# A change to a kernel

A Trainium2 kernel in Tile. Each change is traced through the code before it is run; then its result is given, and at the end why.

## The inputs

From the reference program:

~~~python
D_MODEL = 1024
BATCH = 1
SEQ = 512
DEPTH = 1
DEC_BATCH = 1
DEC_SEQ = 2048
PAST_LEN = 128
POOL_WINDOWS = (2, 4, 8, 16)
POOL_GROUPS = len(POOL_WINDOWS)
POOL_WIDTH = D_MODEL // 2
POOL_GROUP_DIM = POOL_WIDTH // POOL_GROUPS
N_HEADS = 8
QK_NOPE_DIM = 64
QK_ROPE_DIM = 32
QK_HEAD_DIM = QK_NOPE_DIM + QK_ROPE_DIM
V_HEAD_DIM = 64
Q_LORA_RANK = 256
KV_LORA_RANK = 128
ATTN_WIDTH = N_HEADS * V_HEAD_DIM
MIX_WIDTH = POOL_WIDTH + ATTN_WIDTH
IN_PROJ_WIDTH = POOL_WIDTH + Q_LORA_RANK + KV_LORA_RANK + QK_ROPE_DIM
Q_BLOCK = 128
ROPE_THETA = 10000.0
D_FF = 2816
CONV_WIDTH = 3
EPS = 1e-6
kernel_name = 'hymba_pool_mla_convffn_encoder'
_drawn_inputs = setup_inputs
def setup_inputs(seed: int = 0) -> dict:
    key = jax.random.key(seed)
    ks = jax.random.split(key, 20)
    f32 = jnp.float32
    def normal(k, shape, scale):
        return jax.random.normal(k, shape, f32) * scale
    def gain(k, shape):
        return 1.0 + 0.02 * jax.random.normal(k, shape, f32)
    return {
        'x_prompt': normal(ks[0], (BATCH, SEQ, D_MODEL), 1.0),
        'x_sample': normal(ks[1], (DEC_BATCH, DEC_SEQ, D_MODEL), 1.0),
        'norm_mix_g': gain(ks[2], (DEPTH, D_MODEL)),
        'w_in': normal(ks[3], (DEPTH, D_MODEL, IN_PROJ_WIDTH), D_MODEL ** -0.5),
        'q_norm_g': gain(ks[4], (DEPTH, Q_LORA_RANK)),
        'w_uq': normal(ks[5], (DEPTH, Q_LORA_RANK, N_HEADS * QK_HEAD_DIM), Q_LORA_RANK ** -0.5),
        'kv_norm_g': gain(ks[6], (DEPTH, KV_LORA_RANK)),
        'w_ukv': normal(ks[7], (DEPTH, KV_LORA_RANK, N_HEADS * (QK_NOPE_DIM + V_HEAD_DIM)), KV_LORA_RANK ** -0.5),
        'w_pool': normal(ks[8], (DEPTH, POOL_GROUPS, POOL_GROUP_DIM, POOL_GROUP_DIM), POOL_GROUP_DIM ** -0.5),
        'pool_scale': gain(ks[9], (DEPTH, POOL_WIDTH)),
        'w_out': normal(ks[10], (DEPTH, MIX_WIDTH, D_MODEL), MIX_WIDTH ** -0.5),
        'norm_ffn_g': gain(ks[11], (DEPTH, D_MODEL)),
        'w_up': normal(ks[12], (DEPTH, D_MODEL, 2 * D_FF), D_MODEL ** -0.5),
        'conv_w': normal(ks[13], (DEPTH, CONV_WIDTH, 2 * D_FF), CONV_WIDTH ** -0.5),
        'conv_b': normal(ks[14], (DEPTH, 2 * D_FF), 0.02),
        'w_down': normal(ks[15], (DEPTH, D_FF, D_MODEL), D_FF ** -0.5),
        'final_norm_g': gain(ks[16], (D_MODEL,)),
    }
def setup_inputs(seed=0):
    import zlib
    import numpy as np
    out = dict(_drawn_inputs(seed))
    spreads = {}
    factors = {'norm_mix_g': 4.712,
     'q_norm_g': 8.0,
     'kv_norm_g': 8.0,
     'pool_scale': 4.962,
     'norm_ffn_g': 13.149,
     'conv_b': 13.503,
     'final_norm_g': 8.164}
    for name, (base, spread) in spreads.items():
        noise = np.random.default_rng([zlib.crc32(name.encode()), seed]).standard_normal(out[name].shape)
        drawn = base * np.exp(spread * noise) if base else spread * noise
        out[name] = jnp.asarray(drawn.astype(out[name].dtype))
    for name, factor in factors.items():
        out[name] = (out[name] * factor).astype(out[name].dtype)
    return out
~~~

## The kernel

This version passes the check below. Parts that the changes do not touch are left out, as marked.

~~~python
import math
from contextlib import ExitStack
import numpy as np
import concourse.bass as bass
import concourse.tile as tile
from concourse import bass_isa, mybir
from concourse.masks import make_identity
from concourse._compat import with_exitstack
F16 = mybir.dt.float16
F32 = mybir.dt.float32
F32R = mybir.dt.float32r
I32 = mybir.dt.int32
AF = mybir.ActivationFunctionType
ALU = mybir.AluOpType
AX = mybir.AxisListType
PSUM = bass.MemoryType.PSUM
DRAM = bass.MemoryType.DRAM
P = 128
D = 1024
KT = D // P
POOL_W = 512
QL = 256
KVL = 128
RD = 32
HR = RD // 2
ND = 64
QKD = ND + RD
H = 8
ZW = POOL_W + QL + KVL + RD
LATW = ZW - POOL_W
EPS = 1e-6
WINDOWS = (2, 4, 8, 16)
HALO = 8
CT = 256
NT = CT // P
LN_SHIFT = math.log(2.0 ** 14)
SCORE_SCALE = 1.0 / math.sqrt(QKD)
VW = 130
def pow2(e):
    return float(2.0 ** e)
@with_exitstack
def encoder(ctx, tc, ins, outs, seq_names=("x_prompt", "x_sample")):
# ... lines 43 to 48 left out
        seqs.append(dict(x=ins[name][0], y=out[0], S=s, base=base, name=name))
        base += s
    NTOK = base
    DFF = ins["w_down"].shape[1]
    NF = DFF // P
    cpool = ctx.enter_context(tc.tile_pool(name="const", bufs=1))
    dram = ctx.enter_context(tc.tile_pool(name="dram", bufs=1, space=DRAM))
    def tp(name, bufs, side="left", **kw):
        return tc.tile_pool(name=name, bufs=bufs, side=side, reuse_waits="tile", **kw)
    def small(shape, name, dt=F32, p=cpool, **kw):
        return p.tile(shape, dt, name=name, **kw)
    ident = small([P, P], "ident")
# ... lines 61 to 67 left out
    def pow2_scale(m, k, p=cpool, bufs=None):
# ... lines 69 to 75 left out
        c = p.tile([P, n], F32, name=f"p2c{i}", tag=tags[0], bufs=bufs)
        s = p.tile([P, n], F32, name=f"p2s{i}", tag=tags[1], bufs=bufs)
        inv = p.tile([P, n], F32, name=f"p2i{i}", tag=tags[2], bufs=bufs)
# ... lines 79 to 84 left out
    def mul(name, a, b, k=1.0, p=cpool):
        o = p.tile(list(a.shape), F32, name=name)
        if b.shape[-1] == 1:
            dve.tensor_scalar(out=o, in0=a, scalar1=b[:, 0:1], scalar2=k, op0=ALU.mult, op1=ALU.mult)
        else:
            dve.scalar_tensor_tensor(out=o, in0=a, scalar=k, in1=b, op0=ALU.mult, op1=ALU.mult)
        return o
    def recip(name, a, k=1.0, p=cpool):
        o = p.tile(list(a.shape), F32, name=name)
        if k != 1.0:
            dve.tensor_scalar(out=o, in0=a, scalar1=1.0 / k, scalar2=None, op0=ALU.mult)
            dve.reciprocal(o, o)
        else:
            dve.reciprocal(o, a)
        return o
    def split(hi, lo, src, scale=1.0):
        splits((hi, lo, src, scale))
    def splits(*parts):
        for hi, _, src, scale in parts:
            if isinstance(scale, float):
                act.activation(hi, src, AF.Copy, scale=scale)
            else:
                act.activation(hi, src, AF.Identity, scale=scale)
        for hi, lo, src, scale in parts:
            if isinstance(scale, float) and scale == 1.0:
                dve.tensor_tensor(out=lo, in0=src, in1=hi, op=ALU.subtract)
            else:
                dve.scalar_tensor_tensor(out=lo, in0=src, scalar=scale, in1=hi, op0=ALU.mult, op1=ALU.subtract)
    def scale_in_place(src, scale):
        dve.tensor_scalar(out=src, in0=src, scalar1=scale, scalar2=None, op0=ALU.mult)
    def split_by_pool(hi, lo, src, scale):
        if scale is not None:
            scale_in_place(src, scale)
        act.activation(hi, src, AF.Copy)
        pool.tensor_tensor(out=lo, in0=src, in1=hi, op=ALU.subtract)
    def rsqrt_steps(p, t, name):
        n = t.shape[-1]
        r = p.tile([P, n], F32, name=f"r_{name}", tag=f"rs_r{n}")
        pool.tensor_tensor(out=r, in0=t, in1=neg_half[:, :n], op=ALU.pow)
        yield r
        a = p.tile([P, n], F32, name=f"ra_{name}", tag=f"rs_a{n}")
        dve.tensor_tensor(out=a, in0=r, in1=r, op=ALU.mult)
        dve.scalar_tensor_tensor(out=a, in0=a, scalar=-0.5, in1=t, op0=ALU.mult, op1=ALU.mult)
        dve.scalar_tensor_tensor(out=r, in0=a, scalar=1.5, in1=r, op0=ALU.add, op1=ALU.mult)
        yield r
    def rsqrt_newton(p, t, name, mid=None):
        steps = rsqrt_steps(p, t, name)
        next(steps)
        if mid:
            mid()
        return next(steps)
    for s in seqs:
        S = s["S"]
        n = s["name"]
        s["qn"] = dram.tile([P, 2, 4, S], F16, name=f"qn_{n}")
        s["qr"] = dram.tile([P, 2, 2, S], F16, name=f"qr_{n}")
        s["kn"] = dram.tile([P, 2, 4, S], F16, name=f"kn_{n}")
        s["kr"] = dram.tile([RD, 2, S], F16, name=f"kr_{n}")
        s["mp"] = dram.tile([P, 2, 4, S], F16, name=f"mp_{n}")
        s["ma"] = dram.tile([S, 512], F32, name=f"ma_{n}")
        s["x1"] = dram.tile([S, D], F32, name=f"x1_{n}")
        s["h2"] = dram.tile([S, 2 * D], F16, name=f"h2_{n}")
    THREE = ((0, 0), (0, 1), (1, 0))
# ... lines 148 to 150 left out
    V = vpool.tile([P, NTOK // P, H, VW], F16, name="V")
# ... lines 152 to 154 left out
    def load_head(s, h):
        S = s["S"]
        i = 0 if s is seqs[0] else 1
        kt = kq[i].tile([QKD, 2, S], F16, name=f"K_{s['base']}_{h}", tag="K")
        qt = kq[i].tile([QKD, 2, S], F16, name=f"Q_{s['base']}_{h}", tag="Q")
# ... lines 160 to 174 left out
    NC = len(chunks)
    with tp("wA", 1) as wA, tp("pA", 2) as pA, tc.manual_schedule():
        rope_row = wA.tile([P, max(s["S"] for s in seqs) // P, 2 * 16], F32, name="rope_row")
        w_in_s = wA.tile([P, KT, 2, ZW], F16, name="w_in_s")
        w_uq_s = wA.tile([P, 2, 2, 768], F16, name="w_uq_s")
        w_k_s = wA.tile([P, 2, 512], F16, name="w_k_s")
        w_v_s = wA.tile([P, 2, 512], F16, name="w_v_s")
        w_pl_s = wA.tile([P, 4, 2, P], F16, name="w_pl_s")
        gs = small([P, 19], "gs")
        edge = wA.tile([P, 4, 2 * HALO], F32, name="edge")
        def load_x(k):
# ... lines 186 to 189 left out
            ch["xt"] = pA.tile([P, NT, D], F32, name=f"x_{ch['id']}", tag="xt")
# ... lines 191 to 195 left out
            ch["rc"] = pA.tile([P, 2, CT], F32, name=f"rc_{ch['id']}", tag="rc", bufs=3)
            if k > 0:
                nc.sync.dma_start(ch["rc"], ins["rope_col"][:, :, a0:a0 + CT])
        def norm_sq(p, src, name, xn, steps=None):
            ssq = p.tile([P, NT], F32, name=f"ssq_{name}", tag="ssq")
            for t in range(NT):
                if steps:
                    next(steps)
                if xn is src:
                    junk = p.tile([P, D], F32, name=f"junk_{name}{t}", tag="junk", bufs=1)
                else:
                    junk = xn[:, t, :]
                act.activation(junk, src[:, t, :], AF.Square, accum_out=ssq[:, t:t + 1])
            return ssq
        def norm_ap(*a):
            for _ in norm_steps(*a):
                pass
# ... lines 213 to 225 left out
        def norm_rows(p, src, name, xn):
            norm_ap(p, src, name, xn, norm_sq(p, src, name, xn))
        def norm_T(ps, xn, hT, name, kp, g0):
            tpt = ps.tile([P, 2, CT], F32, name=f"tp_{name}{kp}", tag="mm" if ps is psM else "tp")
            for j in range(2):
                k = 2 * kp + j
                for t in range(NT):
                    pe.transpose(tpt[:, j, t * P:(t + 1) * P], xn[:, t, k * P:(k + 1) * P], ident)
            splits(*((hT[:, k, 0, :], hT[:, k, 1, :], tpt[:, k % 2, :], gs[:, g0 + k:g0 + k + 1])
                     for k in (2 * kp, 2 * kp + 1)))
# ... lines 236 to 243 left out
        w_lat_r = rawL.tile([P, KT, LATW], F32, name="w_lat_r")
        w_up_r = rawU.tile([P, KT, POOL_W], F32, name="w_up_r")
        w_uq_r = raw.tile([P, 2, H * QKD], F32, name="w_uq_r")
        w_ukv_r = raw.tile([P, H, 2, 64], F32, name="w_ukv_r")
        w_pl_r = raw.tile([P, 4, P], F32, name="w_pl_r")
        grow = raw.tile([23, P], F32, name="grow")
        crow = raw.tile([2 * NF, 4, P], F32, name="crow")
        am = raw.tile([P, 16], F32, name="am")
        amp = raw.tile([P, 8], F32, name="amp")
# ... lines 253 to 274 left out
        load_x(2)
        def amax(col, src, axis=AX.X, dst=None):
            d = am if dst is None else dst
            dve.tensor_reduce(d[:, col:col + 1], src, axis=axis, op=ALU.max, apply_absolute_value=True)
        def all_max(a, b):
            pool.partition_all_reduce(amr[:, a:b], am[:, a:b], channels=P, reduce_op=bass_isa.ReduceOp.max)
        gps = psL.tile([P, LATW], F32, name="gps", tag="lat")
        pe.transpose(gps[:, :23], grow, ident[:23, :23])
        def s1a(k):
            if k < NC:
                norm_rows(pA, chunks[k]["xt"], chunks[k]["id"], chunks[k]["xt"])
# ... lines 286 to 289 left out
        def w_lat_max(k):
            amax(k, w_lat_r[:, 2 * k:2 * k + 2, :], AX.XY, dst=amp)
# ... lines 292 to 306 left out
        def s1b(k, kp):
            if k >= NC:
                return
            ch = chunks[k]
            if kp == 0:
                ch["hT"] = pA.tile([P, KT, 2, CT], F16, name=f"hT_{ch['id']}", tag="hT")
            norm_T(psM if k <= 1 else psA, ch["xt"], ch["hT"], ch["id"], kp, 0)
        sw, _ = pow2_scale(amr[:, 4:5], 15)
        def split_lat(k):
            split(w_in_s[:, k, 0, POOL_W:ZW], w_in_s[:, k, 1, POOL_W:ZW], w_lat_r[:, k, :], sw[:, 0:1])
        def splits_lat():
            for kp in range(4):
                s1b(0, kp)
                split_lat(2 * kp)
                split_lat(2 * kp + 1)
                if kp in (2, 3):
                    yield
# ... lines 324 to 334 left out
        def lat(k, ts, hook=None):
            ch = chunks[k]
            hT = ch["hT"]
            if ts[0] == 0:
                ch["ssq2"] = pA.tile([P, NT * 2], F32, name=f"ssq2_{ch['id']}", tag="ssq2")
                ch["kr"] = pA.tile([P, NT, RD], F32, name=f"kr_{ch['id']}", tag="kr")
                ch["lps"] = []
            for t in ts:
                if k == 1:
                    lp = psM.tile([P, 512], F32, name=f"lp_{ch['id']}{t}", tag="mm")[:, 0:LATW]
                else:
                    lp = psL.tile([P, LATW], F32, name=f"lp_{ch['id']}{t}", tag="lat")
# ... lines 347 to 354 left out
            for t in ts:
                lp = ch["lps"][t]
                for j, (c0, c1) in enumerate(((0, QL), (QL, QL + KVL))):
                    junk = pA.tile([P, D], F32, name=f"junkl_{ch['id']}{t}{j}", tag="junk", bufs=1)
# ... lines 359 to 362 left out
        def lat_norm(k):
# ... lines 364 to 369 left out
            latn = pA.tile([P, NT, QL + KVL], F32, name=f"latn_{id_}", tag="latn")
# ... lines 371 to 376 left out
            krr = pA.tile([P, NT, RD], F32, name=f"krr_{id_}", tag="krr")
            kt_ = pA.tile([P, NT, RD], F32, name=f"kt_{id_}", tag="krt")
# ... lines 379 to 387 left out
        def split_up(a, b):
            for k in range(a, b):
                hi, lo = (w_in_s[:, k, i, 0:POOL_W] for i in range(2))
                if k % 2:
                    split_by_pool(hi, lo, w_up_r[:, k, :], None)
                else:
                    split(hi, lo, w_up_r[:, k, :], swu[:, 0:1])
# ... lines 395 to 407 left out
        cps = psA.tile([P, 512], F32, name="cps", tag="tp")[:, 0:8 * NF].rearrange("p (k f) -> p k f", k=4)
# ... lines 409 to 427 left out
        def upool(k, m):
            ch = chunks[k]
            if m == 0:
                ch["u"] = pA2.tile([P, 4, CT + 2 * HALO], F32, name=f"u_{ch['id']}", tag="u")
            u = ch["u"]
            mp, j = divmod(m, 2)
            if j == 0:
                ch["ups"] = psM.tile([P, 2, CT], F32, name=f"ups_{ch['id']}{mp}", tag="mm")
# ... lines 436 to 444 left out
        def lat_T(k, part):
            ch = chunks[k]
            id_, latn, s, a0 = ch["id"], ch["latn"], ch["s"], ch["a0"]
            if part == 0:
                ch["lT"] = pA2.tile([P, 3, 2, CT], F16, name=f"lT_{id_}", tag="lT", bufs=2)
            lT = ch["lT"]
            t_ = psA.tile([P, 2, CT], F32, name=f"tl_{id_}{part}", tag="tp")
# ... lines 452 to 457 left out
            krT = pA2.tile([RD, 2, CT], F16, name=f"krT_{id_}", tag="krT", bufs=1)
# ... lines 459 to 464 left out
        def keys_values(k, part):
            ch = chunks[k]
            id_, lT, s, a0 = ch["id"], ch["lT"], ch["s"], ch["a0"]
            if part == 0:
                ks = pA2.tile([P, 2, 4, CT], F16, name=f"ks_{id_}", tag="ks", bufs=1)
                for mp in range(2):
                    kps = psM.tile([P, 2, CT], F32, name=f"kps_{id_}{mp}", tag="mm")
# ... lines 472 to 479 left out
            for t in range(NT):
                vps = psM.tile([P, 512], F32, name=f"vps_{id_}{t}", tag="mm")
# ... lines 482 to 485 left out
        def queries(k):
            ch = chunks[k]
            id_, lT, s, a0 = ch["id"], ch["lT"], ch["s"], ch["a0"]
            qs = pA2.tile([P, 2, 4, CT], F16, name=f"qs_{id_}", tag="qs", bufs=1)
            qrs = pA2.tile([P, 2, 2, CT], F16, name=f"qrs_{id_}", tag="qrs", bufs=1)
            def qmm(c0, nm):
                qps = psM.tile([P, 2, CT], F32, name=f"qps_{nm}", tag="mm")
                for j in range(2):
                    n = 0
                    for kk in range(2):
                        for a, b in THREE:
                            pe.matmul(qps[:, j, :], w_uq_s[:, kk, a, c0 + j * P:c0 + (j + 1) * P], lT[:, kk, b, :],
                                      start=n == 0, stop=n == 5)
                            n += 1
                return qps
            qa = pA2.tile([P, 2, CT], F32, name=f"qa_{id_}", tag="qa", bufs=1)
            qb = pA2.tile([P, 2, CT], F32, name=f"qb_{id_}", tag="qb", bufs=1)
# ... lines 503 to 514 left out
        def pool_sums(k, u, eng):
            ch = chunks[k]
            c, last, id_ = ch["c"], ch["last"], ch["id"]
            W = CT + 2 * HALO
            bufs_ = [pA2.tile([P, 4, W], F32, name=f"s{id_}_{j}", tag=f"s{j}", bufs=1) for j in range(2)]
# ... lines 520 to 534 left out
            for cond, a, e in ((c == 0, 0, 0), (last, CT - HALO, HALO)):
                if cond:
                    for j in range(2):
                        tmp = pA2.tile([P, 2, HALO], F32, name=f"e{id_}_{j}_{e}", tag="edget", bufs=4)
# ... lines 539 to 549 left out
            pls = pA2.tile([P, 2, 4, CT], F16, name=f"pls_{id_}", tag="pls", bufs=1)
# ... lines 551 to 554 left out
        def pool_mix(k):
            ch = chunks[k]
            id_, s, a0, pls = ch["id"], ch["s"], ch["a0"], ch["pls"]
            ms = pA2.tile([P, 2, 4, CT], F16, name=f"ms_{id_}", tag="ms", bufs=1)
            for gp in range(2):
                mps = psM.tile([P, 2, CT], F32, name=f"mps_{id_}_{gp}", tag="mm")
                for j in range(2):
                    g = 2 * gp + j
                    for i, (a, b) in enumerate(THREE):
                        pe.matmul(mps[:, j, :], w_pl_s[:, g, a, :], pls[:, b, g, :], start=i == 0, stop=i == 2)
                split(ms[:, 0, 2 * gp:2 * gp + 2, :], ms[:, 1, 2 * gp:2 * gp + 2, :], mps, pow2(-22))
            nc.sync.dma_start(s["mp"][:, :, :, a0:a0 + CT], ms)
# ... lines 567 to 581 left out
        def sums(n=99):
            for _ in range(n):
                if cur_sum[0] is None:
                    if not to_sum:
                        return
                    x = to_sum.pop(0)
                    cur_sum[0] = (x, pool_sums(x, chunks[x]["u"], pool if x in (0, 1, NC - 1) else dve))
                x, g = cur_sum[0]
                if next(g, 1) == 1:
                    cur_sum[0] = None
                    to_mix.append(x)
                    return
        def mix():
            while to_mix:
                pool_mix(to_mix.pop(0))
# ... lines 597 to 623 left out
        def split_uq(k):
            src = uq_v[:, k]
            hi, lo = (w_uq_s[:, k, i, :] for i in range(2))
            split(v(hi, 0, 512, ND), v(lo, 0, 512, ND), src[:, :, 0:ND], swq[:, 0:1])
            splits(*((v(hi, c, c + P, HR), v(lo, c, c + P, HR), src[:, :, r:r + HR], swqb[:, 0:1])
                     for c, r in ((512, ND), (512 + P, ND + HR))))
# ... lines 630 to 727 left out
    w_o = wC.tile([P, 9, D], F32, name="w_o")
    iswo = wC.tile([P, 1], F32, name="iswo")
    f2 = wC.tile([P, 8], F32, name="f2")
    def w_o_part(m, part):
        return w_o[:, m, part * 512:part * 512 + 512].bitcast(F16)
    def prep_w_out(raw):
        am2 = raw.tile([P, 17], F32, name="am2", bufs=1)
# ... lines 735 to 750 left out
        amr2 = raw.tile([P, 1], F32, name="amr2", bufs=1)
# ... lines 752 to 759 left out
    def split_w_out(m, n=2):
        w = D // n
        for j in range(n):
            c = slice(j * w, j * w + w)
            split(w_o_part(m, 0)[:, c], w_o_part(m, 1)[:, c], w_o[:, m + 1, c], f2[:, m:m + 1])
            yield
# ... lines 766 to 768 left out
    def c_load_m(k):
        if k >= NC:
            return
        ch = chunks[k]
        s, a0, id_ = ch["s"], ch["a0"], "C" + ch["id"]
        ch["ot"] = pCa.tile([P, NT, 512], F32, name=f"ot_{id_}", tag="ot")
        nc.sync.dma_start(ch["ot"], s["ma"][a0:a0 + CT, :].rearrange("(t p) c -> p t c", p=P))
        ch["mpt"] = pCa.tile([P, 2, 4, CT], F16, name=f"mpt_{id_}", tag="mpt")
        nc.sync.dma_start(ch["mpt"], s["mp"][:, :, :, a0:a0 + CT])
    def c_oT(k, mp, n=2, ps=None):
# ... lines 779 to 782 left out
        if mp == 0:
            ch["mat"] = pCa.tile([P, 2, 4, CT], F16, name=f"mat_{id_}", tag="mat")
        mat = ch["mat"]
        if ps is None:
            ps = psY.tile([P, 2, CT], F32, name=f"tpo_{id_}{mp}", tag="tp")
# ... lines 788 to 792 left out
    def c_mm(ch, t, nn, m, ps):
        for i, (a, b) in enumerate(THREE):
            pe.matmul(ps, ch["mpt" if m < 4 else "mat"][:, a, m % 4, t * P:(t + 1) * P],
                      w_o_part(m, b)[:, nn * 512:(nn + 1) * 512],
                      start=m == 0 and i == 0, stop=m == 7 and i == 2)
    with tp("pB", 2) as pB, tp("psX", 1, "right", space=PSUM) as psX, \
         tp("psT", 1, "right", space=PSUM) as psT, tc.manual_schedule():
        kq[1] = pB
        ones_f = pB.tile([P, 256], F32, name="ones_f", tag="mr2")
        dve.memset(ones_f, 1.0)
        ones2 = pB.tile([P, P], F32R, name="ones2", bufs=1)
        dve.tensor_copy(ones2, ones_f[:, 0:P])
        p3 = pB.tile([P, 2, 4, 32], F32, name="p3", bufs=1)
        dve.memset(p3, 0.0)
        units = []
        for s in seqs:
            S = s["S"]
# ... lines 810 to 823 left out
        def bank(name):
            nbank[0] += 1
            return (psS if nbank[0] % 7 else psT).tile([P, 512], F32, name=name, tag="st")
        def st_scores(i, b):
# ... lines 828 to 836 left out
            for t in range(t0, t1):
                for n, (x, y) in enumerate(THREE):
                    pe.matmul(st[:, (t - t0) * w:(t - t0 + 1) * w], kt[:, x, t * P:(t + 1) * P],
                              qt[:, y, u["q0"]:u["q0"] + w], start=n == 0 and t == t0, stop=n == 2,
                              skip_group_check=True)
        def st_max(i, b):
            u = units[i]
            w = u["w"]
            t0, t1 = u["banks"][b]
            st = u["st"][b]
            if t1 - t0 == 4:
                if b == 0:
                    u["mx4"] = pB.tile([P, 4, P], F32, name=f"mx4_{i}", tag="mx4")
                dve.tensor_reduce(u["mx4"][:, b, :], st.rearrange("p (t q) -> p q t", q=w), axis=AX.X, op=ALU.max)
            elif b:
                for t in range(2):
                    dve.tensor_tensor(out=u["mx"][:, :w], in0=st[:, t * w:(t + 1) * w], in1=u["mx"][:, :w], op=ALU.max)
            else:
                u["mx"] = pB.tile([P, 256], F32, name=f"mx_{i}", tag="mx")
                dve.tensor_reduce(u["mx"][:, :w], st[:, :(t1 - t0) * w].rearrange("p (t q) -> p q t", q=w), axis=AX.X,
                                  op=ALU.max)
        def st_fold(i):
            u = units[i]
            if len(u["banks"]) == 4:
                u["mx"] = pB.tile([P, 256], F32, name=f"mx_{i}", tag="mx")
                dve.tensor_reduce(u["mx"][:, 0:P], u["mx4"].rearrange("p b q -> p q b"), axis=AX.X, op=ALU.max)
        def side_tile(i):
            if ("x", i) not in state:
                state["x", i] = psX.tile([P, 512], F32, name=f"x_{i}", tag="x")
            return state["x", i]
        def st_T(i):
            u = units[i]
            xp = side_tile(i - 1)
            old = units[i - 1 - LAG]["nq"] if i > LAG else 1
            u["alone"] = u["nq"] > 1 or old > 1
            u["mrp"] = xp[:, 512 - u["w"]:] if u["alone"] else xp[:, 129:129 + P]
            xp = u["xp"] = xp[:, 512 - u["w"]:]
            for j in range(u["nq"]):
                pe.matmul(xp[:, j * P:(j + 1) * P], u["mx"][:, j * P:(j + 1) * P], ident, is_transpose=True,
                          start=u["alone"], stop=True, skip_group_check=True)
        def st_redT(i):
            u = units[i]
            nq = u["nq"]
            mc = pB.tile([P, 2], F32, name=f"mc_{i}", tag="mc")
            m = mc[:, 0:nq]
            dve.tensor_reduce(m, u["xp"][:, :nq * P].rearrange("p (j k) -> p j k", j=nq), axis=AX.X, op=ALU.max)
            hi, lo = p3[:, 0:nq, :, 0], p3[:, 0:nq, :, 1]
            mb = m.rearrange("p (j o) -> p j o", o=1).to_broadcast([P, nq, 4])
            dve.tensor_scalar(out=hi.bitcast(I32), in0=mb.bitcast(I32), scalar1=-4096, scalar2=None,
                              op0=ALU.bitwise_and)
            for j in range(nq):
                dve.tensor_scalar(out=lo[:, j], in0=mb[:, j], scalar1=p3[:, j, 0, 0:1], scalar2=None,
                                  op0=ALU.subtract)
        def st_rep(i):
            u = units[i]
            nq, w = u["nq"], u["w"]
            for j in range(nq):
                pe.matmul(u["mrp"][:, j * P:(j + 1) * P], p3[:, j].rearrange("p a b -> p (a b)"), ident,
                          is_transpose=True, start=u["alone"], stop=True, skip_group_check=True)
            mr = pB.tile([P, 256], F32R, name=f"mr2_{i}", tag="mr2")
            act.activation(mr[:, :w], u["mrp"][:, :w], AF.Copy, scale=-1.0)
            u["mr"] = mr
        def st_r1(i, b):
            u = units[i]
            w = u["w"]
            t0, t1 = u["banks"][b]
            n = t1 - t0
            r = slice(32 * b, 32 * b + 2)
            pe.matmul(u["st"][b][:, :n * w].rearrange("p (t q) -> p t q", q=w), ones2[r, :],
                      u["mr"][r, :w].rearrange("p (o q) -> p o q", o=1).to_broadcast([2, n, w]), start=False,
                      stop=True, skip_group_check=True, tile_position=(32 * b, 0))
        def cols(u, b):
            t0, t1 = u["banks"][b]
            return slice(t0 * u["w"], t1 * u["w"])
        def st_exp(i, b):
            u = units[i]
            if b == 0:
                u["pf"] = pB.tile([P, 2048], F32, name=f"pf_{i}", tag="pf")
            c = cols(u, b)
            act.activation(u["pf"][:, c], u["st"][b][:, :c.stop - c.start], AF.Exp, bias=ln_shift[:, 0:1],
                           scale=cs[:, 0:1])
        def st_hi(i, b):
            u = units[i]
            if "ph" not in u:
                u["ph"] = pB.tile([P, 2048], F16, name=f"ph_{i}", tag="ph", bufs=3)
                u["pl"] = pB.tile([P, 2048], F16, name=f"pl_{i}", tag="pl", bufs=3)
            c = cols(u, b)
            if b == 2 and len(u["banks"]) == 4:
                c = slice(c.start, cols(u, 3).stop)
            if b in (1, 2):
                dve.tensor_copy(u["ph"][:, c], u["pf"][:, c])
            elif b == 0:
                act.activation(u["ph"][:, c], u["pf"][:, c], AF.Copy)
        def st_lo(i, b):
            u = units[i]
            c = cols(u, b)
            pool.tensor_tensor(out=u["pl"][:, c], in0=u["pf"][:, c], in1=u["ph"][:, c], op=ALU.subtract)
        def st_pv(i, part):
            u = units[i]
            s, h, nq, nkt, w = u["s"], u["h"], u["nq"], u["nkt"], u["w"]
            if part == 0:
                op = side_tile(i + LAG) if units[min(i + LAG + 1, NU - 1)]["nq"] == 1 else bank(f"op_{i}")
# ... lines 939 to 949 left out
        def st_out(i):
# ... lines 951 to 955 left out
            if key not in state:
                state[key] = pB.tile([P, 4, VW], F32, name=f"t_{i}", tag="tacc")
# ... lines 958 to 962 left out
        def st_out2(i):
# ... lines 964 to 968 left out
            if (qi + nq) % 4 == 0 or (qi + nq) * P == s["S"]:
                n = qi % 4 + nq
                ri = pB.tile([P, 4], F32, name=f"ri_{i}", tag="ri")
                dve.reciprocal(ri[:, :n], tt[:, :n, 128])
                okey = ("o", s["base"], h // 2, grp)
                if h % 2 == 0:
                    state[okey] = pB.tile([P, 4, P], F32, name=f"o_{i}", tag="opair", bufs=5)
# ... lines 976 to 983 left out
        NU = len(units)
        prep = prep_w_out(pB)
        LAG = 2
        PARTS = [0, 10, 16]
        ps_first = {}
        def c_mm2(t, m):
            for nn in range(2):
                if (t, nn) not in ps_first:
                    ps_first[t, nn] = psS.tile([P, 512], F32, name=f"ps_C0{t}{nn}", tag="st")
                c_mm(chunks[0], t, nn, m, ps_first[t, nn])
        def run(fn, k, *a):
            if 0 <= k < NU:
                fn(k, *a)
        def some(fn, k, bs):
            if 0 <= k < NU:
                for b in bs:
                    if b < len(units[k]["banks"]):
                        fn(k, b)
        step = dict(
            r=lambda i: some(st_r1, i, range(4)),
            e=lambda i: some(st_exp, i, range(4)),
            e0=lambda i: some(st_exp, i, range(3)),
            e1=lambda i: some(st_exp, i, [3]),
            A=lambda i: run(st_pv, i - LAG, 0),
            P=lambda i: run(st_pv, i - LAG, 1),
            L=lambda i: some(st_scores, i + 1, [3]),
            a=lambda i: some(st_scores, i + 2, [0]),
            b=lambda i: some(st_scores, i + 2, [1]),
            c=lambda i: some(st_scores, i + 2, [2]),
            t=lambda i: some(st_scores, i + 3, [0]),
            u=lambda i: some(st_scores, i + 3, [1]),
            v=lambda i: some(st_max, i + 3, [0]),
            w=lambda i: some(st_max, i + 3, [1]),
            M=lambda i: some(st_max, i + 1, [3]),
            x=lambda i: some(st_max, i + 2, [0]),
            y=lambda i: some(st_max, i + 2, [1]),
            z=lambda i: some(st_max, i + 2, [2]),
            N=lambda i: run(st_fold, i + 1),
            f=lambda i: some(st_hi, i, [1]),
            h=lambda i: some(st_hi, i, [0]),
            i=lambda i: some(st_hi, i, [2]),
            l0=lambda i: some(st_lo, i, [0]),
            l1=lambda i: some(st_lo, i, [1]),
            l2=lambda i: some(st_lo, i, [2]),
            l3=lambda i: some(st_lo, i, [3]),
            T=lambda i: run(st_T, i + 1),
            d=lambda i: run(st_redT, i + 1),
            R=lambda i: run(st_rep, i + 1),
            o=lambda i: run(st_out, i - LAG),
            q=lambda i: run(st_out2, i - LAG - 1))
        START = ["a b x y", "a b T d t x u y R", "r e T d t R x y u f l1 h l0",
                 "r e T d t R x y u f l1 h l0", "r e T d A P R x y f l1 h l0 o q"]
        ORDER2 = "r e T d a b x R f l1 y h A P q o l0 c z"
        ORDER = "r e0 A L M N P o e1 a T d f l1 b R i c h l0 l2 l3 x y z q"
        for i in range(-2, NU):
            whole = units[min(max(i, 0) + 1, NU - 1)]["nq"] == 1
            for x in (START[i + 2] if i + 2 < len(START) else ORDER if whole else ORDER2).split():
                step[x](i)
            if i >= NU // 4 and i % 4 in (0, 1):
                next(prep, None)
            if i == NU - 8:
                for _ in prep:
                    pass
# ... lines 1047 to 1049 left out
        for i in range(NU, NU + LAG):
# ... lines 1051 to 1055 left out
            if m == 1:
                for mp in range(2):
                    c_oT(0, mp, 2, psS.tile([P, 512], F32, name=f"tpo_C0{mp}", tag="st")
# ... lines 1059 to 1069 left out
    CMAX = 512
    BMAX = max(sum(n for _, _, n in b) for b in downs)
    NCH = max(len(b) for b in ups + downs)
    NTM = CMAX // P
    PIECES = [(p0, min(8, NF - p0)) for p0 in range(0, NF, 8)]
# ... lines 1075 to 1081 left out
    sF = pE.tile([P, 2 * NF], F32, name="sF", bufs=1)
    sD = pE.tile([P, KT], F32, name="sD", bufs=1)
    isD = pE.tile([P, KT], F32, name="isD", bufs=1)
    invG = pE.tile([P, NF], F32, name="invG", bufs=1)
    i2 = pE.tile([P, 1], F32, name="i2", bufs=1)
    for s in seqs:
        if s["S"] > CMAX:
            s["ue"] = pE.tile([P, 2 * NF], F32, name=f"ue_{s['name']}", bufs=1)
    cw = ctab[:, 0:3, :]
    G_ = [None]
    h2, nxt = [], []
    def load_h2(bi, ci):
        if ci >= len(ups[bi]):
            return
        s, a, n = ups[bi][ci]
        last = a + n == s["S"]
        hi = a + n + (not last)
        t = pH.tile([P, 2 * KT, CMAX], F16, name=f"h2_{bi}_{ci}", tag="hy")
        m = -(-(hi - a) // 16) * 16
        a0 = min(a, s["S"] - m)
        for k in (0, KT):
            nc.sync.dma_start_transpose(t[:, k:k + KT, 0:m], s["h2"][a0:a0 + m, k * P:(k + KT) * P])
        h2.append((t.rearrange("p (k r) t -> p k r t", r=2)[:, :, :, a - a0:hi - a0], hi - a, a == 0, last))
    def h2_ready(ci, k):
        if ci >= len(ups[0]):
            return False
        s, a, n = ups[0][ci]
        return (s["base"] + min(a + n, s["S"] - 1)) // CT <= k
    def load_up(bi, f):
        raws = []
        for side in range(2):
            col = f + side * NF
            wr = pW.tile([P, KT, P], F32, name=f"wr_{bi}_{f}_{side}", tag="wr")
            nc.sync.dma_start(wr, w_up[:, :, col * P:(col + 1) * P])
            raws.append(wr)
        return raws
    sF2 = sF.rearrange("p (s f) -> p s f", s=2)
    cw2 = cw.rearrange("p k (s f) -> p k s f", s=2)
    def prep_up(bi, f, raws, ws):
        if bi == 0:
            am = pE.tile([P, 2], F32, name=f"wam_{f}", tag="wam")
            for side, wr in enumerate(raws):
                dve.tensor_reduce(am[:, side:side + 1], wr, axis=AX.XY, op=ALU.max, apply_absolute_value=True)
            ar = pE.tile([P, 2], F32, name=f"war_{f}", tag="war")
# ... lines 1126 to 1132 left out
        for side, wr in enumerate(raws):
            col = f + side * NF
            w = pW.tile([P, KT, 2, P], F16, name=f"ws_{bi}_{f}_{side}", tag="ws", bufs=4)
# ... lines 1136 to 1138 left out
    def up_chunk(bi, f, ci, ws, h2, gm, hook=None):
# ... lines 1140 to 1142 left out
        for side in range(2):
            col = f + side * NF
            ps = psU_[0].tile([P, 512], F32, name=f"up_{bi}_{f}_{ci}_{side}", tag="u")
# ... lines 1146 to 1153 left out
            c = pE.tile([P, CMAX], F32, name=f"c_{bi}_{f}_{ci}_{side}", tag=f"c{side}",
# ... lines 1155 to 1173 left out
    def up_scale(bi, f, gm):
        gmx = pE.tile([P, 1], F32, name=f"gmx_{bi}_{f}", tag="gmx")
        dve.tensor_reduce(gmx, gm[:, :len(ups[bi])], axis=AX.X, op=ALU.max)
        sG, iG = pow2_scale(gmx, 15, p=pE)
        dve.tensor_copy(invG[:, f:f + 1], iG)
        return sG
    def up_split(bi, f, ci, sG, gf):
        o = sum(x[2] for x in ups[bi][:ci])
        n = ups[bi][ci][2]
        split(G_[0][:, f, 0, o:o + n], G_[0][:, f, 1, o:o + n], gf[:, :n], sG[:, 0:1])
    def up_done(bi, f, gm, gfs):
        sG = up_scale(bi, f, gm)
        for ci, gf in enumerate(gfs):
            up_split(bi, f, ci, sG, gf)
    def g_scale(bi, nm, f0, f1, rr):
        imx = pE.tile([P, 1], F32, name=f"imx{nm}_{bi}", tag="imx")
        dve.tensor_reduce(imx, invG[:, f0:f1], axis=AX.X, op=ALU.max)
        imr = pE.tile([P, 1], F32, name=f"imr{nm}_{bi}", tag=f"imr{nm}")
        pool.partition_all_reduce(imr, imx, channels=P, reduce_op=bass_isa.ReduceOp.max)
        sM = pE.tile([P, 1], F32, name=f"sM{nm}_{bi}", tag="sM")
        dve.reciprocal(sM, imr)
        dve.tensor_scalar(out=rr[:, f0:f1], in0=invG[:, f0:f1], scalar1=sM[:, 0:1], scalar2=None, op0=ALU.mult)
        return imr
    def load_down(bi, d):
        raws = []
        for pi, (p0, pn) in enumerate(PIECES):
            wr = pW.tile([P, 8, P], F32, name=f"wd_{bi}_{d}_{pi}", tag="wr")
            nc.sync.dma_start(wr[:, :pn, :], w_dn[:, p0:p0 + pn, d * P:(d + 1) * P])
            raws.append(wr)
        return raws
    def max_down(d, raws):
        am = pE.tile([P, 4], F32, name=f"dam_{d}", tag="dam")
        for pi, (p0, pn) in enumerate(PIECES):
            dve.tensor_reduce(am[:, pi:pi + 1], raws[pi][:, :pn, :], axis=AX.XY, op=ALU.max, apply_absolute_value=True)
        am1 = pE.tile([P, 1], F32, name=f"dam1_{d}", tag="dam1")
        dve.tensor_reduce(am1, am[:, :len(PIECES)], axis=AX.X, op=ALU.max)
        ar = pE.tile([P, 1], F32, name=f"dar_{d}", tag="dar")
        pool.partition_all_reduce(ar, am1, channels=P, reduce_op=bass_isa.ReduceOp.max)
        return ar
    def scale_down(d, ar):
        sc, inv = pow2_scale(ar, 15, p=pE)
        dve.tensor_copy(sD[:, d:d + 1], sc)
        dve.tensor_copy(isD[:, d:d + 1], inv)
    def split_down(bi, d, raws, rr, f0, f1, out):
        if f0 >= f1:
            return
        fs = pE.tile([P, NF], F32, name=f"fs_{bi}_{d}_{f0}", tag="fs")
        dve.tensor_scalar(out=fs[:, f0:f1], in0=rr[:, f0:f1], scalar1=sD[:, d:d + 1], scalar2=None, op0=ALU.mult)
        for f in range(f0, f1):
            pi, fi = divmod(f, 8)
            if fi == 0:
                out.append(pW.tile([P, 8, 2, P], F16, name=f"wds_{bi}_{d}_{pi}", tag="ws", bufs=4))
            w = out[pi]
            split(w[:, fi, 0, :], w[:, fi, 1, :], raws[pi][:, fi, :], fs[:, f:f + 1])
    def down_mm(bi, d, ci, w, f0, f1, acc, hooks=()):
        s, a, n = downs[bi][ci]
        o = sum(x[2] for x in downs[bi][:ci])
        for f in range(f0, f1):
            part = int(f == NF - 1)
            if f in (0, NF - 1):
                acc[part] = psU_[0].tile([P, 512], F32, name=f"dn{part}_{bi}_{d}_{ci}", tag="u")
            if f in hooks:
                run_post()
            for x, y in THREE:
                pe.matmul(acc[part][:, :n], w[f // 8][:, f % 8, x, :], G_[0][:, f, y, o:o + n],
                          start=f in (0, NF - 1) and (x, y) == (0, 0), stop=f >= NF - 2 and (x, y) == (1, 0))
    def down_sum(bi, d, ci, acc, ysc):
        n = downs[bi][ci][2]
        yt = pE.tile([P, CMAX], F32, name=f"yt_{bi}_{d}_{ci}", tag="c0")
        act.activation(yt[:, :n], acc[0][:, :n], AF.Identity, scale=ysc[0][:, 0:1])
        dve.scalar_tensor_tensor(out=yt[:, :n], in0=acc[1][:, :n], scalar=ysc[1][:, 0:1], in1=yt[:, :n],
                                 op0=ALU.mult, op1=ALU.add)
        return yt
    def down_post(bi, d, ci, yt, ys, ssq):
        nt = downs[bi][ci][2] // P
        yp = psY.tile([P, 4, P], F32, name=f"yp_{bi}_{d}_{ci}", tag="tp")
# ... lines 1250 to 1259 left out
    def gained(y, d, eng):
        g = fng[:, d * P:(d + 1) * P].rearrange("p (o c) -> p o c", o=1).to_broadcast([P, y.shape[1], P])
        eng.tensor_tensor(out=y, in0=y, in1=g, op=ALU.mult)
    post = []
    def run_post():
        if post:
            bi, d, ci, yt, ys, ssq = post.pop(0)
            down_post(bi, d, ci, yt, ys, ssq)
            if d == KT - 1 and bi + 1 < len(blocks):
                load_h2(bi + 1, ci)
    def final_norm(bi, ci, ys, ssq):
# ... lines 1271 to 1273 left out
        sq = pE.tile([P, NTM], F32, name=f"sq_{bi}_{ci}", tag="sq")
# ... lines 1275 to 1278 left out
        parts = 2 if end else 1
# ... lines 1280 to 1290 left out
    with tp("pC", 2) as pC, tc.manual_schedule():
# ... lines 1292 to 1294 left out
        def c_load(k):
            if k >= NC:
                return
            ch = chunks[k]
            s, a0, id_ = ch["s"], ch["a0"], "C" + ch["id"]
            if k > 1:
                c_load_m(k)
            ch["xt"] = pC.tile([P, NT, D], F32, name=f"xt_{id_}", tag="xt", bufs=3)
            nc.sync.dma_start(ch["xt"], s["x"][a0:a0 + CT, :].rearrange("(t p) d -> p t d", p=P))
        def c_add(ch, t, ps):
            xt = ch["xt"]
            for nn in range(2):
                c = slice(nn * 512, (nn + 1) * 512)
                dve.scalar_tensor_tensor(out=xt[:, t, c], in0=ps[t, nn], scalar=iswo[:, 0:1], in1=xt[:, t, c],
                                         op0=ALU.mult, op1=ALU.add)
        def c_norm(k):
# ... lines 1311 to 1314 left out
            xn = pC.tile([P, NT, D], F32, name=f"xn_{id_}", tag="xn", bufs=1)
# ... lines 1316 to 1319 left out
            rows = pC.tile([P, NT, KT, 2, P], F16, name=f"rows_{id_}", tag="rows")
# ... lines 1321 to 1327 left out
        gB = pC.tile([P, D], F32, name="gB", bufs=1)
# ... lines 1329 to 1331 left out
        for k in range(NC):
# ... lines 1333 to 1343 left out
            else:
                pss = {(t, nn): psS.tile([P, 512], F32, name=f"ps_C{k}{t}{nn}", tag="st")
# ... lines 1346 to 1370 left out
        gm = pE.tile([P, NCH], F32, name="gm_0_0", tag="gm")
# ... lines 1372 to 1375 left out
    with tp("pG", 1) as pG, tc.manual_schedule():
        G_[0] = pG.tile([P, NF, 2, BMAX], F16, name="G")
        fng = pG.tile([P, D], F32, name="fng")
        nc.scalar.dma_start(fng, ins["final_norm_g"].rearrange("(o d) -> o d", o=1).to_broadcast([P, D]))
        def run_all(g):
            for _ in g:
                pass
        for bi, (up, dn) in enumerate(blocks):
            nb = len(up)
            rr = pE.tile([P, NF], F32, name=f"rr_{bi}", tag="rr")
            for f in range(NF):
# ... lines 1387 to 1391 left out
                else:
                    gm = pE.tile([P, NCH], F32, name=f"gm_{bi}_{f}", tag="gm")
# ... lines 1394 to 1429 left out
            for ci, (s, a, n) in enumerate(dn):
                t = pH.tile([P, NTM, D], F32, name=f"y_{bi}_{ci}", tag="hy")
                nc.sync.dma_start(t[:, :n // P, :], s["x1"][a:a + n, :].rearrange("(t p) d -> p t d", p=P))
                ys.append(t)
                ssq.append(pE.tile([P, NTM, KT], F32, name=f"ssq_{bi}_{ci}", tag=f"fssq{ci}", bufs=1))
            h2.clear()
            for d in range(KT):
                w, dws = dws, []
                ysc = []
                for nm, im in (("A", imA), ("B", imB)):
                    y_ = pE.tile([P, 1], F32, name=f"ysc{nm}_{bi}_{d}", tag=f"ysc{nm}")
# ... lines 1441 to 1505 left out
def shape_constants(S):
# ... lines 1507 to 1511 left out
    col = np.stack([np.tile(cos.T, (H, 1)), np.tile(sin.T, (H, 1))], axis=1) * np.float32(2.0 ** -20)
# ... lines 1513 to 1518 left out
_INS = ["x_prompt", "x_sample", "norm_mix_g", "w_in", "q_norm_g", "w_uq", "kv_norm_g", "w_ukv", "w_pool", "pool_scale",
        "w_out", "norm_ffn_g", "w_up", "conv_w", "conv_b", "w_down", "final_norm_g"]
def build(arrays):
    import concourse.bacc as bacc
    nc = bacc.Bacc("TRN2", target_bir_lowering=False, num_devices=1)
    aps = {k: nc.dram_tensor(f"in_{k}", v.shape, mybir.dt.from_np(v.dtype), kind="ExternalInput").ap()
           for k, v in arrays.items()}
    outs = [nc.dram_tensor(f"out_{i}", arrays[k].shape, F32, kind="ExternalOutput").ap()
            for i, k in enumerate(("x_prompt", "x_sample"))]
    with tile.TileContext(nc) as tc:
        encoder(tc, aps, outs)
    return nc
def kernel(**inputs):
    from concourse.bass_utils import run_bass_kernel_spmd
    arrays = {k: np.ascontiguousarray(inputs[k]) for k in _INS}
    arrays.update(shape_constants(max(arrays["x_prompt"].shape[1], arrays["x_sample"].shape[1])))
    nc = build(arrays)
    r = run_bass_kernel_spmd(nc, [{f"in_{k}": v for k, v in arrays.items()}], core_ids=[0])
    return tuple(r.results[0][f"out_{i}"] for i in range(2))
~~~

## The check

Each version is built for the chip and then run in the instruction-level simulator with its race detector on. The run must end, and the outputs must be finite and agree with the reference within bounds. A version can fail by a data race, a semaphore race, a deadlock, NaN or inf, wrong values, a read of memory that it has not written, or a refusal by the build. The simulator fills memory that was never written with NaN and refuses most reads of bytes that still belong to an earlier tile. Tile gives a tile its slot at its first write; tiles of one tag take their slots in the order in which the code first writes them, while other ready work may be reordered; a deadlock over slots is found when the kernel is built. The race detector takes semaphore waits and drains, with what follows from them, as order. Queue order serves between TensorE's matmuls and transposes, except in the row-tile case below; on another engine it does not order a compute instruction's write after an earlier compute instruction's read, whatever the distance. It also counts as data races, when nothing orders them, two engines on one PSUM bank and 32-partition quadrant, reads included; two matmuls from different row tiles of one tiling mode into one bank and quadrant; and two Pool instructions in which different Q7 cores both read or both write the same 16 partitions, the cores being counted from each operand's start partition. A wait on an engine's compute instruction covers its earlier compute instructions. Most reads of SBUF or PSUM bytes last written under another tensor's name are refused, padding included.

## Change 1, to the kernel above

~~~diff
--- before.py
+++ after.py
@@ -846,8 +846,11 @@
             st = u["st"][b]
             if t1 - t0 == 4:
                 if b == 0:
-                    u["mx4"] = pB.tile([P, 4, P], F32, name=f"mx4_{i}", tag="mx4")
-                dve.tensor_reduce(u["mx4"][:, b, :], st.rearrange("p (t q) -> p q t", q=w), axis=AX.X, op=ALU.max)
+                    u["mx3"] = pB.tile([P, P, 3], F32, name=f"mx3_{i}", tag="mx3")
+                if b == 3:
+                    u["mx2"] = pB.tile([P, P], F32, name=f"mx2_{i}", tag="mx2")
+                dve.tensor_reduce(u["mx2"] if b == 3 else u["mx3"][:, :, b], st.rearrange("p (t q) -> p q t", q=w),
+                                  axis=AX.X, op=ALU.max)
             elif b:
                 for t in range(2):
                     dve.tensor_tensor(out=u["mx"][:, :w], in0=st[:, t * w:(t + 1) * w], in1=u["mx"][:, :w], op=ALU.max)
@@ -859,27 +862,26 @@
             u = units[i]
             if len(u["banks"]) == 4:
                 u["mx"] = pB.tile([P, 256], F32, name=f"mx_{i}", tag="mx")
-                dve.tensor_reduce(u["mx"][:, 0:P], u["mx4"].rearrange("p b q -> p q b"), axis=AX.X, op=ALU.max)
+                dve.tensor_reduce(u["mx"][:, 0:P], u["mx3"], axis=AX.X, op=ALU.max)
         def side_tile(i):
             if ("x", i) not in state:
                 state["x", i] = psX.tile([P, 512], F32, name=f"x_{i}", tag="x")
             return state["x", i]
         def st_T(i):
             u = units[i]
-            xp = side_tile(i - 1)
-            old = units[i - 1 - LAG]["nq"] if i > LAG else 1
-            u["alone"] = u["nq"] > 1 or old > 1
-            u["mrp"] = xp[:, 512 - u["w"]:] if u["alone"] else xp[:, 129:129 + P]
-            xp = u["xp"] = xp[:, 512 - u["w"]:]
-            for j in range(u["nq"]):
-                pe.matmul(xp[:, j * P:(j + 1) * P], u["mx"][:, j * P:(j + 1) * P], ident, is_transpose=True,
-                          start=u["alone"], stop=True, skip_group_check=True)
+            xp = u["xp"] = side_tile(i - 1)[:, 256:512]
+            parts = [u["mx"][:, j * P:(j + 1) * P] for j in range(u["nq"])]
+            if u["nq"] == 1:
+                parts.append(u["mx2"])
+            for j, part in enumerate(parts):
+                pe.matmul(xp[:, j * P:(j + 1) * P], part, ident, is_transpose=True, start=True, stop=True,
+                          skip_group_check=True)
         def st_redT(i):
             u = units[i]
             nq = u["nq"]
             mc = pB.tile([P, 2], F32, name=f"mc_{i}", tag="mc")
             m = mc[:, 0:nq]
-            dve.tensor_reduce(m, u["xp"][:, :nq * P].rearrange("p (j k) -> p j k", j=nq), axis=AX.X, op=ALU.max)
+            dve.tensor_reduce(m, u["xp"].rearrange("p (j k) -> p j k", j=nq), axis=AX.X, op=ALU.max)
             hi, lo = p3[:, 0:nq, :, 0], p3[:, 0:nq, :, 1]
             mb = m.rearrange("p (j o) -> p j o", o=1).to_broadcast([P, nq, 4])
             dve.tensor_scalar(out=hi.bitcast(I32), in0=mb.bitcast(I32), scalar1=-4096, scalar2=None,
@@ -891,10 +893,10 @@
             u = units[i]
             nq, w = u["nq"], u["w"]
             for j in range(nq):
-                pe.matmul(u["mrp"][:, j * P:(j + 1) * P], p3[:, j].rearrange("p a b -> p (a b)"), ident,
-                          is_transpose=True, start=u["alone"], stop=True, skip_group_check=True)
+                pe.matmul(u["xp"][:, j * P:(j + 1) * P], p3[:, j].rearrange("p a b -> p (a b)"), ident,
+                          is_transpose=True, start=True, stop=True, skip_group_check=True)
             mr = pB.tile([P, 256], F32R, name=f"mr2_{i}", tag="mr2")
-            act.activation(mr[:, :w], u["mrp"][:, :w], AF.Copy, scale=-1.0)
+            act.activation(mr[:, :w], u["xp"][:, :w], AF.Copy, scale=-1.0)
             u["mr"] = mr
         def st_r1(i, b):
             u = units[i]
@@ -921,11 +923,11 @@
                 u["ph"] = pB.tile([P, 2048], F16, name=f"ph_{i}", tag="ph", bufs=3)
                 u["pl"] = pB.tile([P, 2048], F16, name=f"pl_{i}", tag="pl", bufs=3)
             c = cols(u, b)
-            if b == 2 and len(u["banks"]) == 4:
-                c = slice(c.start, cols(u, 3).stop)
-            if b in (1, 2):
+            if len(u["banks"]) == 4:
+                c = slice(c.start, cols(u, b + 1).stop)
+            if b == (2 if len(u["banks"]) == 4 else 1):
                 dve.tensor_copy(u["ph"][:, c], u["pf"][:, c])
-            elif b == 0:
+            else:
                 act.activation(u["ph"][:, c], u["pf"][:, c], AF.Copy)
         def st_lo(i, b):
             u = units[i]
@@ -1002,8 +1004,6 @@
         step = dict(
             r=lambda i: some(st_r1, i, range(4)),
             e=lambda i: some(st_exp, i, range(4)),
-            e0=lambda i: some(st_exp, i, range(3)),
-            e1=lambda i: some(st_exp, i, [3]),
             A=lambda i: run(st_pv, i - LAG, 0),
             P=lambda i: run(st_pv, i - LAG, 1),
             L=lambda i: some(st_scores, i + 1, [3]),
@@ -1018,10 +1018,9 @@
             x=lambda i: some(st_max, i + 2, [0]),
             y=lambda i: some(st_max, i + 2, [1]),
             z=lambda i: some(st_max, i + 2, [2]),
-            N=lambda i: run(st_fold, i + 1),
-            f=lambda i: some(st_hi, i, [1]),
-            h=lambda i: some(st_hi, i, [0]),
-            i=lambda i: some(st_hi, i, [2]),
+            F=lambda i: run(st_fold, i + 2),
+            h=lambda i: run(st_hi, i, 0),
+            f=lambda i: run(st_hi, i, 2 if len(units[i]["banks"]) == 4 else 1) if i >= 0 else None,
             l0=lambda i: some(st_lo, i, [0]),
             l1=lambda i: some(st_lo, i, [1]),
             l2=lambda i: some(st_lo, i, [2]),
@@ -1033,8 +1032,8 @@
             q=lambda i: run(st_out2, i - LAG - 1))
         START = ["a b x y", "a b T d t x u y R", "r e T d t R x y u f l1 h l0",
                  "r e T d t R x y u f l1 h l0", "r e T d A P R x y f l1 h l0 o q"]
-        ORDER2 = "r e T d a b x R f l1 y h A P q o l0 c z"
-        ORDER = "r e0 A L M N P o e1 a T d f l1 b R i c h l0 l2 l3 x y z q"
+        ORDER2 = "r e A P o T d a b x R f l1 y h q l0 c z F"
+        ORDER = "r e A L a P M x T d o b h R y l0 l1 c z F f l2 l3 q"
         for i in range(-2, NU):
             whole = units[min(max(i, 0) + 1, NU - 1)]["nq"] == 1
             for x in (START[i + 2] if i + 2 < len(START) else ORDER if whole else ORDER2).split():
~~~

### Trace

1. The diff, in its order.
   - `st_max`: tag `mx4` [P,4,P] becomes `mx3` [P,P,3] for banks 0 to 2, and `mx2` [P,P] for bank 3.
   - `st_fold`: reduces `mx3` into `mx[:, 0:P]`, without bank 3.
   - `st_T`: always columns 256:512 of `side_tile(i - 1)`, always `start=True`; for `nq == 1`, `mx2` is transposed into the second 128 columns.
   - `st_redT`: reduces all 256 columns of `xp`. `st_rep`: writes and reads `xp` in place of `mrp`, with `start=True`.
   - `st_hi`: for four banks a call covers banks b and b+1; DVE for b=2 (or b=1 with two banks), otherwise ACT.
   - `step`: `e0`, `e1`, `N` and `i` go; `F` folds unit i+2; `h` is `st_hi(i, 0)`; `f` is `st_hi(i, 2)` with four banks, else `st_hi(i, 1)`.
   - `ORDER2` and `ORDER`: reordered.

2. Shapes of the units. The builder of `units` is partly left out, but `st_redT`, `cols` and the `START` strings show two kinds. A unit with `nq` 2 has w = 256, so a bank of 512 fp32 holds two key tiles; a 512-token sequence has four key tiles and hence two banks. A unit with `nq` 1 has w = 128, four key tiles a bank, and 16 key tiles in the 2048-token sequence, so four banks. `START` handles only banks 0 and 1, so two-bank units come first. With two query tiles a unit, the prompt makes 2 units for each of 8 heads: units 0 to 15 if heads run in order, and whole units from 16.

3. Space of the new tags. `mx4` took 2048 bytes a buffer, 4096 with the pool's two. `mx3` takes 1536 and `mx2` 512, again 4096 for two each. No growth.

4. Does the max still cover all four banks? At a middle i in `ORDER`, `M` writes `mx2` of i+1 and then `T` reads it. `mx` of i+1 came from `F` one trip before, after `x`, `y` and `z` of that unit filled `mx3[:, :, 0..2]`. For the first whole unit 16: at i=14 `ORDER2` runs `a b x ... y ... c z F`, so three columns are filled, then folded; at i=15 `L ... M ... T` adds bank 3. `st_redT` then reduces 256 columns, both halves written by `T`. This closes. For `nq` 2, both query tiles are transposed and `mx2` is not touched.

5. Does `start=True` in the side tile destroy the P·V sums? The side tile of index i carries `st_pv(i - LAG)` and the transposes for unit i+1. The Trainium skill's PSUM page says that a first matmul clears the written bits of the whole bank on its quadrants, not the data. Harm needs a sum still open. In `ORDER`, `A` and `P` both precede `T` and `R`; in `ORDER2`, `A P o T` likewise. TensorE writes land in issue order, so the P·V group has ended. `st_out` afterwards needs data only. The transposes begin at column 256; the exact P·V columns are in left-out lines of `st_pv`, but the older layout put the replica at 129, which places P·V in columns 0 to 128. In `START` at i=2, `T d A P R` has `A` and `P` for a unit whose op goes to `bank(...)` while later units have `nq` 2, a different bank. Engine overlap on one bank is ordered by Tile.

6. Bank rotation. Seven score banks exist by `nbank[0] % 7`. At the head of a middle `ORDER` trip, unit i holds four and unit i+1 three. `e` frees four; `L`, `a`, `b`, `c` take four. Each new bank follows in rotation the oldest one freed, with its readers (`e`, and earlier `x`, `y`, `z` or `M`) written before. No cycle appears.

7. Operands. The reduce into `mx3[:, :, b]` is a step-3 fp32 SBUF write from one PSUM source, on DVE. The Pool subtract stays in SBUF. Nothing illegal.

8. Now `ph` and `pl`. `st_lo(i, b)` reads `ph[:, cols(b)]`, so each `l` must follow its `st_hi`. In a whole-unit `ORDER` trip: `h` writes banks 0 and 1 (columns 0:1024), then `l0 l1`; `f` writes banks 2 and 3 (1024:2048), then `l2 l3`. That closes. In an `ORDER2` trip with a two-bank unit: `f` writes bank 1 (512:1024), `l1` reads it; `h` writes 0:512, `l0` reads it. That closes too.

9. Is the order string chosen by unit i, whose `ph` is split? No: `whole = units[min(max(i, 0) + 1, NU - 1)]["nq"] == 1` looks at unit i+1. At i=15, unit 15 has two banks but unit 16 has `nq` 1, so `ORDER` runs on a two-bank unit.
   - `e` writes `pf` columns 0:1024.
   - `h` is `st_hi(15, 0)`: `len(u["banks"])` is 2, so c = 0:512. It creates `ph_15` and writes 0:512 only.
   - `l0` reads `ph` 0:512, written.
   - `l1`: `some` admits bank 1, as 1 < 2. Pool reads `ph[:, 512:1024]`.
   - Only later does `f`, here `st_hi(15, 1)`, write `ph[:, 512:1024]`.

   So `l1` reads half of `ph_15` before any write to it in the program.

10. Can scheduling mend this? The dependency that Tile sees is a read followed by a write, so `f` is held behind `l1`. `ph` rotates over three slots, so the slot's columns 512:1024 last belonged to an earlier unit's `ph`, under another name. The old string had `f l1` in that order, with `f` being bank 1, so the transition was safe before. Another arrangement of `units` does not escape: a change from a whole unit to a two-bank unit would run `ORDER2`, whose `f l1 ... h` reads bank 1 of a four-bank unit before `h` writes it.

11. Weighing. Steps 4 to 7 leave no fault. Step 10 leaves one that is met on every schedule, at the last two-bank unit before the whole units: a Pool read of `ph` columns 512:1024 that nothing has written under that name. The read itself should be refused before any wrong value could reach an output. The forecast is a refused read of stale or unwritten memory.

Verdict before the run: it reads memory that it has not written, or goes out of bounds (chance of passing: 4 in 100).

### Result

The version read memory that it had not written, or went out of bounds.

~~~text
RuntimeError: Attempt to read data for sbuf tensor ph_15_5366 (id: 528) accessed memory that's potentially conflicting with
  - ph_12_5123 (line 923, id: 503)
~~~

## Trying a fix

Step 9: at i=15, l1 reads ph_15 columns 512:1024, still ph_12's, before f writes them. ORDER slips likewise in placing T before o: nq 2 unit 13's sums in side_tile(15), likely 258 columns or more, meet transposes at 256. Both pairs need reordering.

~~~diff
--- before.py
+++ after.py
@@ -1034,5 +1034,5 @@
                  "r e T d t R x y u f l1 h l0", "r e T d A P R x y f l1 h l0 o q"]
         ORDER2 = "r e A P o T d a b x R f l1 y h q l0 c z F"
-        ORDER = "r e A L a P M x T d o b h R y l0 l1 c z F f l2 l3 q"
+        ORDER = "r e A L a P M x o T d b h R y l0 c z F f l1 l2 l3 q"
         for i in range(-2, NU):
             whole = units[min(max(i, 0) + 1, NU - 1)]["nq"] == 1
~~~

With f before l1, both unit shapes write each half of ph before Pool reads it. With o before T, unit 13, and likewise 14 and 15, leave the side tile before the transposes overwrite its upper half, as in ORDER2. No tile or byte is added. The risk is in left-out lines of st_pv and st_out, or another fault that the early refusal hid; neither weighs heavily. Chance of passing: 84 in 100.

The patched version passed the check.

The run confirms the repair of `ph`: `f` now precedes `l1`. The patched version was not run on a chip. Moving `o` before `T` rests on a guess at left-out `st_pv` lines, and no run tested it alone, so "Both pairs need reordering" is proven for `f` and `l1` only. The patch gives up letting `T` start before `st_out`. Choosing the whole string by unit i's own banks would not do: at i=15 it would run `ORDER2`, which has no `L` and no `M`, and unit 16 needs both before `T`. The order of `f`, `h` and the `l` steps could follow unit i's banks.

## Why change 1 failed

The deciding rule is the check's refusal to read bytes last written under another tensor's name. Before the change, `ORDER` ran on this trip too, but its string had `f l1`, with `f` being bank 1. A chip would be harmed (not run): by the code, `pl` would be computed from an earlier unit's `ph`, while `ph` later received the right value, so the pair would no longer sum to `pf`.

The trace in hindsight. The forecast was right. Step 9 decided it, and step 10 showed why scheduling cannot help; the message's names bear out step 2's inferred unit numbering and the three-slot rotation.

Step 5 is false where it says that the older layout "places P·V in columns 0 to 128": offset 129 served only when `alone` was false. Where `old > 1`, the old code put a whole unit's transposes at 512 - 128 = 384, which leaves room for two query tiles' sums. That the changed version's columns overlap them is likely but not shown: the layout is in left-out `st_pv` lines, the failing run stopped earlier, and the patched version moved `o` in the same edit. Step 11's finding that steps 4 to 7 leave no fault is therefore not shown for step 5.

Step 6 rested on the left-out size of `psS`; the patched version built and ran, so no slot deadlock exists there.

To carry over. When a step's meaning changes with the unit's bank count, run the order strings by hand at the trip where the unit kind changes, and check whether the string is chosen by the current unit or the next one.
